# A change to a kernel

A Trainium2 kernel in raw Bass for eight cores. Each change is traced through the code before it is run; then its result is given, and at the end why.

## The inputs

From the reference program:

~~~python
D_MODEL = 2048
BATCH = 8
SEQ = 2048
DEPTH = 1
CHUNK = 64
SUB_CHUNK = 16
N_SUB = CHUNK // SUB_CHUNK
A_HEADS = 8
A_HEAD_DIM = 128
A_WIDTH = A_HEADS * A_HEAD_DIM
B_HEADS = 4
B_KEY_DIM = 128
B_VAL_DIM = 256
B_KEY_WIDTH = B_HEADS * B_KEY_DIM
B_VAL_WIDTH = B_HEADS * B_VAL_DIM
GK_RANK = 16
GATE_LOGIT_NORMALIZER = 16.0
IN_WIDTH = 4 * A_WIDTH + 2 * B_KEY_WIDTH + 2 * B_VAL_WIDTH + GK_RANK + 2 * D_MODEL
FFN_HIDDEN = -(-(8 * D_MODEL) // (3 * 256)) * 256
N_MOD = 6
EPS = 1e-6
kernel_name = "hgrn2_gla_parallel_hybrid_adaln"
def setup_inputs(seed: int = 0) -> dict:
    key = jax.random.key(seed)
    ks = jax.random.split(key, 20)
    D, L = D_MODEL, DEPTH
    def nrm(k, shape, s):
        return jax.random.normal(k, shape, jnp.float32) * s
    return {
        "x": nrm(ks[0], (BATCH, SEQ, D), 1.0),
        "c": nrm(ks[1], (BATCH, D), 1.0),
        "w_ada": nrm(ks[2], (L, D, N_MOD * D), 0.5 * D ** -0.5),
        "b_ada": nrm(ks[3], (L, N_MOD * D), 0.01),
        "norm1_w": 1.0 + nrm(ks[4], (L, D), 0.02),
        "w_in": nrm(ks[5], (L, D, IN_WIDTH), D ** -0.5),
        "w_gk2": nrm(ks[6], (L, GK_RANK, B_KEY_WIDTH), GK_RANK ** -0.5),
        "b_gk2": nrm(ks[7], (L, B_KEY_WIDTH), 0.01),
        "lb_param": nrm(ks[8], (L + 1, A_WIDTH), 0.5),
        "a_norm_w": 1.0 + nrm(ks[9], (L, A_HEAD_DIM), 0.02),
        "b_norm_w": 1.0 + nrm(ks[10], (L, B_VAL_DIM), 0.02),
        "w_up_a": nrm(ks[11], (L, A_WIDTH, D), A_WIDTH ** -0.5),
        "w_up_b": nrm(ks[12], (L, B_VAL_WIDTH, D), B_VAL_WIDTH ** -0.5),
        "w_o": nrm(ks[13], (L, D, D), D ** -0.5),
        "norm2_w": 1.0 + nrm(ks[14], (L, D), 0.02),
        "w_ffn_in": nrm(ks[15], (L, D, 2 * FFN_HIDDEN), D ** -0.5),
        "w_ffn_out": nrm(ks[16], (L, FFN_HIDDEN, D), FFN_HIDDEN ** -0.5),
        "final_norm_w": 1.0 + nrm(ks[17], (D,), 0.02),
    }
~~~

## The kernel

This version passes the check below. Parts that the changes do not touch are left out, as marked.

~~~python
import numpy as np
import concourse.bass as bass
import concourse.mybir as mybir
from concourse.bass_utils import run_bass_kernel_spmd
from contextlib import ExitStack
F32 = mybir.dt.float32
BF16 = mybir.dt.bfloat16
AF = mybir.ActivationFunctionType
ALU = mybir.AluOpType
D = 2048
T = 2048
ST = 1024
NST = T // ST
EPS = 1e-6
KB = 1024
NSLOT = 10
# ... lines 17 to 19 left out
SM_NF = 128
# ... lines 21 to 27 left out
HEADS = [('B', 0), ('A', 0), ('A', 1), ('B', 1), ('A', 2), ('A', 3), ('B', 2), ('A', 4), ('A', 5), ('B', 3), ('A', 6), ('A', 7)]
NSTEP = {'A': 8, 'B': 12, 'C': 8}
TAIL = {
    'A': [['T1'], ['A0', 'KV0'], ['A1'], ['O00', 'KV1'], ['N0'], ['O10'], ['N1'], []],
    'B': [['A0', 'KV0'], ['A1'], ['O00'], ['O01', 'KV1'], ['N0'], ['O10'], ['O11'], ['N1']],
# ... lines 33 to 40 stand in the diff
        mine = steps.setdefault(at, [])
        for _ in range(parts):
            if n % 4 == 0 and n > 0:
                mine.append(('turn', blk + n // 4 - 1))
            mine.append(('part', blk + n // 4, n % 4))
# ... lines 46 to 56 stand in the diff
class Count:
    def __init__(self, h, name):
# ... lines 59 to 62 left out
    def up(self, key=None, by=1):
        self.n += by
        if key is not None:
            self.marks[key] = self.n
        return by
    def at(self, key):
        return self.marks.get(key, 1) if Count.counting else self.marks[key]
# ... lines 70 to 73 left out
        self.at = {}
class NoIns:
    def then_inc(self, sem, by=1):
        return self
class NoEngine:
    def wait_ge(self, sem, value):
        return None
    def matmul(self, *a, **k):
        return NoIns()
    def transpose(self, *a, **k):
        return NoIns()
    def activation(self, *a, **k):
        return NoIns()
# ... lines 87 to 90 left out
    def scalar_tensor_tensor(self, *a, **k):
        return NoIns()
# ... lines 93 to 98 left out
    def dma_start(self, *a, **k):
        return NoIns()
def build_nc():
    nc = bass.Bass("TRN2", target_bir_lowering=False, dynamic_dma_scratch_size=4096)
    def din(name, shape):
        return nc.dram_tensor(name, list(shape), F32, kind="ExternalInput").ap()
# ... lines 105 to 117 left out
    outT = nc.dram_tensor("outT", [16, 128, T], F32, kind="ExternalOutput").ap()
    es = ExitStack()
    with es:
# ... lines 121 to 124 left out
        PBb = es.enter_context(nc.psum_tensor("PB", [128, 4096], F32))
        def mem(base, off, n, dt, parts=128):
            size = n * (2 if dt == BF16 else 4)
            ap = base[0:parts, off // 4:(off + size) // 4]
# ... lines 129 to 132 left out
            return mem(R23b, off, n, dt, parts)
        def cs(off, n, dt, parts=128):
# ... lines 135 to 140 stand in the diff
        cm = cs(o, 512, F32); o += 2048
        m2 = cs(o, 512, BF16); o += 1024
        ident = cs(o, 128, BF16); o += 256
        ones = cs(o, 128, BF16); o += 256
        smalls = cs(o, NSM, F32); o += 768
        mod = cs(o, 96, F32); o += 384
# ... lines 147 to 163 left out
        def sm(c0, n=1):
            return smalls[:, c0:c0 + n]
        hT = [r1(kc * 2048, 1024, BF16) for kc in range(16)]
        yT = [r1(32 * KB + c * 2048, 1024, BF16) for c in range(16)]
        xres = [r23(58 * KB + fc * 4096, 1024, F32) if fc < 8 else r1(32 * KB + (fc - 8) * 4096, 1024, F32) for fc in range(16)]
# ... lines 169 to 180 left out
        actT = [r23(Wb + j * 2048, 1024, BF16) for j in range(12)]
        sg = r23(54 * KB, 1024, F32)
        sqG = [r23(0, 1024, BF16), r23(2 * KB, 1024, BF16)]
        rsG = F5
# ... lines 185 to 211 left out
        class SevenLong:
            def __init__(self, kh, keeps):
# ... lines 214 to 225 left out
                B = {name: (lambda k, n, lo=lo, hf=hf: chunks(lo + k, n, hf))
# ... lines 227 to 252 left out
        def vt_of(i, ec, b, parts=slice(0, 128)):
            S = set_of(i)
# ... lines 255 to 271 left out
        def bank(b):
            return PBb[:, b * 512:(b + 1) * 512]
        pt_bf = PBb[:, 2048:2560].bitcast(BF16)
        pq = PBb[:, 2048:3072]
        pr = PBb[:, 3072:4096]
        B_T, B_A, B_S, B_O = 4, 5, 6, 7
        def sem(name):
            return Count(es.enter_context(nc.semaphore(name)), name)
        full_pd = [sem(f"product_full_{i}") for i in range(2)]
# ... lines 281 to 283 left out
        pe_sq = sem("squares_added")
        pe_ada = sem("modulation_part_done")
        act_small = sem("scalar_smalls_done")
        act_sq = sem("squares_written")
        act_norm = sem("norm_root_done")
# ... lines 289 to 300 left out
        dve_out = sem("output_scaled")
        product7 = sem("part_product_done")
        act_seven = sem("part_read_by_scalar")
        dve_seven = sem("part_read_by_vector")
# ... lines 305 to 310 left out
        osem = [es.enter_context(nc.semaphore(f"output_stored_{i}")) for i in range(16)]
        csem = {k: es.enter_context(nc.semaphore(f"constant_landed_{k}")) for k in ('cm', 'm2', 'ident', 'smalls', 'wgk2', 'wgkl', 'm128', *EARLY)}
        pd = Uses()
# ... lines 314 to 326 left out
        ring = Ring()
        def pair_of(u):
            return (u % 4) // 2
        def level(u):
            return 2 * (u // 4) + u % 2 + 1
        def pd_use(key):
            u = pd.n
            pd.n += 1
            pd.at[key] = u
            return u
# ... lines 337 to 340 left out
        def pd_ap(key, n=512):
            c = (spare[key] if key in spare else pd.at[key] % 4) * 512
            return PBb[:, c:c + n]
# ... lines 344 to 349 left out
        def wait_evicted(e, key):
            if key in spare:
                wait_bank_read(e, spare[key], key)
            else:
                u = pd.at[key]
                e.wait_ge(free_pd[pair_of(u)].h, level(u))
        def read_of(key):
            return free[spare[key]] if key in spare else free_pd[pair_of(pd.at[key])]
# ... lines 358 to 371 left out
        def slot_ap(key, n, dt=BF16):
            return mem(WRb, ring.at.get(key, (0, 1))[0] * 4096, n, dt)
        def wait_loaded(e, key):
            i, turn = ring.at.get(key, (0, 1))
            e.wait_ge(wsem[i], 16 * turn)
# ... lines 377 to 380 left out
        def wait_pair_free(e, u):
            wait_left(e, pair_of(u))
            if u >= 4 and u % 2 == 0:
                e.wait_ge(free_pd[pair_of(u)].h, 2 * (u // 4))
        def pe_half(e, key, wkey, chunks, hf, each=None, width=128):
            u = pd_use(key)
            p = pair_of(u)
            wait_pair_free(e, u)
            wait_loaded(e, wkey)
            w = slot_ap(wkey, 2048)
            out = bank(u % 4)
            nk = len(chunks)
            for kc in range(nk):
                if each is not None:
                    each(kc)
                ins = e.matmul(out, w[:, kc * 128:(kc + 1) * 128], H(chunks[kc], hf), start=(kc == 0), stop=(kc == nk - 1))
            ins.then_inc(full_pd[p].h, full_pd[p].up(key))
# ... lines 398 to 452 left out
        def pe_squares(e, src, acc, key, first, last, halves=(0, 1)):
            for hf in halves:
                ins = e.matmul(bank(acc + hf), ones, H(src, hf), start=first, stop=last)
            ins.then_inc(pe_sq.h, pe_sq.up(key))
# ... lines 457 to 520 left out
        def pe_values(e, s, i, part):
# ... lines 522 to 527 left out
            for b in range(2):
                at = (2 * part + b) * 128
                for kc in range(16):
                    w = slot_ap(('v%d' % (kc // 8), s, i), 2048)[:, kc % 8 * 256:kc % 8 * 256 + 256]
                    ins = e.matmul(bank(u % 4)[:, b * 256:b * 256 + 256], hT[kc][:, at:at + 128], w, start=kc == 0, stop=kc == 15)
            ins.then_inc(full_pd[p].h, full_pd[p].up(key))
        def pe_transposes(e, src, key):
            bank_use(B_T, key)
            wait_bank_free(e, B_T)
            for b in range(8):
                ins = e.transpose(pt_bf[:, b * 128:(b + 1) * 128], src[:, b * 128:(b + 1) * 128], ident)
            ins.then_inc(full[B_T].h, full[B_T].up(key))
        def pe_step(e, s, i, step):
            kind, h = HEADS[i]
            S = set_of(i)
            dv, ne, C, nch = geom(i)
            if step in ('V0', 'V1'):
                ec = int(step[1])
# ... lines 546 to 551 stand in the diff
                hf = int(step[1])
                bank_use(B_A, (step, s, i))
# ... lines 554 to 559 left out
                for j in range(4):
                    b = 4 * hf + j
                    ins = e.matmul(bank(B_A)[:, j * 128:(j + 1) * 128], S.P[:, b * 128:(b + 1) * 128], S.Q[:, b * 128:(b + 1) * 128],
# ... lines 563 to 582 left out
            elif step[0] == 'O':
# ... lines 584 to 589 left out
                for j in range(4):
# ... lines 591 to 595 left out
                    for cc in range(npc):
                        ci = j * npc + cc
                        c0 = b * 128 + cc * C
                        ins = e.matmul(bank(B_A)[:, j * 128 + cc * C:j * 128 + cc * C + C],
# ... lines 600 to 602 left out
            elif step[0] == 'N':
# ... lines 604 to 608 left out
                for ec in range(ne):
                    ins = e.matmul(bank(nb), ones, S.SQ[ec], start=(ec == 0), stop=(ec == ne - 1))
                ins.then_inc(full[nb].h, full[nb].up((step, s, i)))
        def kv_place(C, c, ci):
            if C == 64:
# ... lines 614 to 621 stand in the diff
                e.wait_ge(csem['ident'], 16)
                pe_gk_low(e, s)
# ... lines 624 to 626 left out
            for i, (kind, h) in enumerate(HEADS):
# ... lines 628 to 639 left out
        def pe_merge(e, s):
# ... lines 641 to 655 left out
            for fc in range(2, 16):
                pe_seven(e, ('m', s, fc), ('m', s, fc - 1) if fc > 2 else None, ('ma', s, fc), ('mb', s, fc), seven_m, act_seven, fc == 2)
# ... lines 658 to 667 stand in the diff
                if step[0] == 'turn':
                    bank_use(B_O, ('turn', blk))
                    wait_bank_free(e, B_O)
                    wait_bank_read(e, B_S, ('ada', blk))
                    pe_ada_turn(e, blk, bank(B_O), full[B_O], ('turn', blk))
                else:
                    kq = step[2]
                    if kq == 0:
                        bank_use(B_S, ('ada', blk))
                        wait_bank_free(e, B_S)
                    pe_ada_part(e, blk, kq, B_S * 512, full[B_S], ('ada', blk))
        def act_ada_steps(e, steps):
            for step in steps:
                if step[0] == 'turn':
                    blk = step[1]
                    e.wait_ge(full[B_S].h, full[B_S].at(('ada', blk)))
                    e.activation(out=row_of(blk), in_=bank(B_S), func=AF.Copy).then_inc(free[B_S].h, free[B_S].up())
        def dve_ada_steps(e, steps):
            for step in steps:
                if step[0] == 'turn':
                    blk = step[1]
                    e.wait_ge(full[B_O].h, full[B_O].at(('turn', blk)))
                    dve_turn(e, blk, bank(B_O)[:, 0:4], free[B_O])
                    if blk == 19:
                        wait_bank_read(e, B_O, ('turn', blk))
                        e.scalar_tensor_tensor(out=a2, in0=mod[:, 64:80], scalar=1.0, in1=sm(SM_N2, 16), op0=ALU.add, op1=ALU.mult).then_inc(
                            dve_mod.h, dve_mod.up('a2'))
        def load_ada_steps(e, steps):
            for step in steps:
                if step[0] == 'part':
                    _, blk, kq = step
                    load(e, ('ada', blk, kq), w_ada_d[blk * 4 + kq], 2048, pe_ada if kq < 3 else full[B_S],
                         ('ada', blk, kq) if kq < 3 else ('ada', blk))
# ... lines 701 to 798 left out
            def ahead():
                for k in pull:
                    if k == 0:
                        wait_banks_67(e)
                    add_input()
                    if k < 16:
                        todo.append(k)
                    return
# ... lines 807 to 829 left out
        def plain_quarter(s, q):
            return q == 3 and s + 1 < NST
# ... lines 832 to 849 left out
        def pe_fo_two(e, s, q):
# ... lines 851 to 858 left out
            for hf in (1, 0):
                for kc, row in enumerate(rows):
                    ins = e.matmul(bank(u[hf] % 4), w[:, kc * 128:(kc + 1) * 128], H(row, hf), start=kc == 0, stop=kc == len(rows) - 1)
# ... lines 862 to 868 left out
        def pairs_left(keys):
            first = (pd.n % 4) // 2
            odd = keys[-1] if len(keys) % 2 == 0 else keys[-2]
            left[first] = [(dve_seven, (odd, 'x12b'))]
            left[1 - first] = [(dve_seven, (odd, 'x21')), (dve_seven, (keys[-1], 'x21'))]
        def pe_fo(e, s, q):
            pe_fo_two(e, s, q)
            e.wait_ge(act_norm.h, act_norm.at(('rsD', s, 1)))
            for n in range(7):
# ... lines 878 to 902 stand in the diff
            def turn(n):
# ... lines 904 to 906 left out
                wait_bank_read(e, B_S, ('ada', blk))
                pe_ada_turn(e, blk, bank(B_O), full[B_O], ('turn', blk))
            def add_chunks(g):
                for part in range(4):
# ... lines 911 to 915 left out
                    for c in range(4 * g, 4 * g + 4):
# ... lines 917 to 922 left out
                        for b in range(2):
                            at = (2 * part + b) * 128
                            ins = e.matmul(pd_ap(key)[:, b * 256:b * 256 + 256], hT[c][:, at:at + 128], w, start=c == 0 and b == 0, stop=c == 15,
                                           skip_group_check=True)
# ... lines 927 to 959 left out
        def act_rsqrt(e, dst, src, n, key):
            e.activation(out=dst, in_=src, func=AF.Ln, bias=EPS, scale=1.0 / n).then_inc(act_norm.h, act_norm.up())
            e.wait_ge(act_norm.h, act_norm.n)
            e.activation(out=dst, in_=dst, func=AF.Exp, scale=-0.5).then_inc(act_norm.h, act_norm.up(key))
# ... lines 964 to 966 left out
        def act_front_part(e, s, i, slot):
            kind, h = HEADS[i]
            S = set_of(i)
# ... lines 970 to 1048 left out
        def act_step(e, s, i, step):
            S = set_of(i)
# ... lines 1051 to 1097 left out
        def act_merge(e, s):
# ... lines 1099 to 1109 left out
            def gates7(fc):
# ... lines 1111 to 1122 left out
                e.wait_ge(dve_seven.h, dve_seven.at((key, 'c21')))
                e.activation(out=plain('mb', 0, fc), in_=seven_bank(key, 2), func=AF.Sigmoid).then_inc(act_seven.h, act_seven.up((key, 'c21')))
                e.wait_ge(dve_seven.h, dve_seven.at((key, 'c12')))
# ... lines 1126 to 1129 left out
                for step in TAIL['A'][slot]:
                    act_step(e, s, 11, step)
# ... lines 1132 to 1141 stand in the diff
        def act_out(e, s):
            def square(fc):
                if fc >= 2:
                    e.wait_ge(pe_sq.h, pe_sq.at(('o', s, fc - 2, 1)))
                out_written(e, s, fc, 1)
                e.activation(out=sqD[fc % 2], in_=xres[fc], func=AF.Square).then_inc(act_sq.h, act_sq.up(('o', s, fc, 1)))
            for n, fc in enumerate(OUT7):
                key = ('o7', s, fc)
                A, _, B = (bank(b) for b in out_set.get(key, (0, 0, 0)))
# ... lines 1151 to 1160 left out
            for hf in range(2):
                for fc in range(OUT_LAST, 16):
                    two = (fc - 2, 1) if hf == 0 and fc < OUT_LAST + 2 else (fc - 2, hf) if fc >= OUT_LAST + 2 else (14 + fc % 2, 0)
# ... lines 1164 to 1186 left out
        def act_ffn(e, s):
# ... lines 1188 to 1218 left out
            two = iter(range(17, 33)) if s + 1 < NST else iter(())
            def ahead(parts):
                for k in parts:
                    if k < 16:
                        wait_loaded(e, ('x', s + 1, 0, k))
                        e.activation(out=slot_ap(('x', s + 1, 0, k), 1024), in_=slot_ap(('x', s + 1, 0, k), 1024, F32), func=AF.Square).then_inc(act_sq.h, act_sq.up(('n', k)))
                    elif k == 16:
                        e.wait_ge(pe_sq.h, pe_sq.at(('n', 15)))
                        act_rsqrt(e, pr, pr, D, ('rsN', s + 1))
                    else:
                        c = k - 17
                        e.wait_ge(dve_x.h, dve_x.at(('n', c)))
                        e.activation(out=hT[c], in_=slot_ap(('x', s + 1, 1, c), 1024, F32), func=AF.Identity, bias=col(mod, c),
                                     scale=col(a1, c)).then_inc(act_h.h, act_h.up(('h', s + 1, c)))
                    return
            for q in range(4):
                for j in range(3 if q == 0 else 0, GROUP[q]):
                    if q == 0 and s == 0:
                        act_ada_steps(e, ADA_FFN.get(j, ()))
                    gate7(G0[q] + j)
                    if takes_input(q, j):
# ... lines 1240 to 1250 stand in the diff
                else:
                    act_fo_last(e, s)
            if s + 1 < NST:
                act_gk_low(e, s + 1)
                e.wait_ge(pe_sq.h, pe_sq.at(('g', s, 15)))
                act_rsqrt(e, rsG, pq, D, ('rsG', s))
        def wait_seed(e, n, plain, pairs):
            if n < 2:
                wait_evicted(e, (*plain, n, 1))
            else:
                e.wait_ge(dve_seven.h, dve_seven.at(((pairs, *plain[1:], 2 * n - 2 if n > 2 else 4), 'x21')))
        def act_fo_seed(e, s, q, n):
            key = ('fo7', s, q, 2 + 2 * n)
            A, _, B = (bank(b) for b in out_set.get(key, (0, 0, 0)))
            wait_seed(e, n, ('fo', s, q), 'fo7')
            e.wait_ge(product7.h, product7.at((key, 'P1')))
            e.activation(out=B, in_=A, func=AF.Copy).then_inc(act_seven.h, act_seven.up((key, 'seed')))
        def act_fo_last(e, s):
            def square(fc):
                if fc >= 2:
# ... lines 1271 to 1302 stand in the diff
            e.activation(out=condw.rearrange("p (k w) -> p k w", w=32)[:, :, 0:1], in_=sm(SM_CT, 16).rearrange("p (k o) -> p k o", o=1),
# ... lines 1304 to 1310 left out
            e.activation(out=nanw, in_=sm(SM_ANW), func=AF.Identity, scale=-1.0).then_inc(act_small.h, act_small.up('nanw'))
            e.activation(out=nbgk, in_=sm(SM_BGK, 4), func=AF.Identity, scale=-1.0).then_inc(act_small.h, act_small.up('nbgk'))
            e.wait_ge(act_small.h, act_small.n)
            def row(n):
# ... lines 1315 to 1349 left out
        def dve_front_part(e, s, i, slot):
            kind, h = HEADS[i]
            S = set_of(i)
# ... lines 1353 to 1400 left out
        def dve_decayed(e, s, i, C):
            S = set_of(i)
# ... lines 1403 to 1414 left out
        def dve_step(e, s, i, step):
            S = set_of(i)
# ... lines 1417 to 1421 left out
            elif step[:2] == 'KV':
# ... lines 1423 to 1433 left out
                for ci in range(nch):
# ... lines 1435 to 1437 left out
                    ins = e.scalar_tensor_tensor(out=state(ci + 1), in0=state(ci), scalar=col(S.ebl, c), in1=bank(bk)[:, sl * dv:(sl + 1) * dv],
# ... lines 1439 to 1450 left out
        def dve_norm(e, s, i, hf):
            kind, h = HEADS[i]
            S = set_of(i)
            ne = geom(i)[1]
            for ec in range(ne):
                e.wait_ge(act_tail.h, act_tail.at(('rstd', s, i, hf)))
                dve_self(e, dve_y)
                e.tensor_tensor(out=t_t, in0=o_sb[ec if ne > 1 else hf], in1=rstd_t, op=ALU.mult).then_inc(dve_y.h, dve_y.up())
                dve_self(e, dve_y)
                wait_evicted(e, ('g%d' % ec, s, i, 1))
                nw = nanw if kind == 'A' else col(sm(SM_BNW, 2), ec)
# ... lines 1462 to 1476 stand in the diff
                        for step in TAIL[HEADS[i - 1][0]][slot] if slot < 8 else ():
                            dve_step(e, s, i - 1, step)
                            if step[0] == 'N':
                                due.append((i - 1, int(step[1])))
                    if s == 0 and (i, slot - 1) in ADA_AT:
# ... lines 1482 to 1538 left out
        def dve_merge(e, s):
# ... lines 1540 to 1547 left out
            def up(name, fc):
                for hf in range(2):
                    dst = H(Fw[2 * (fc % 3) + (name == 'ub')], hf)
                    if fc < 2:
                        wait_evicted(e, ('mb' if name == 'ub' else 'ma', s, fc, 1))
                    else:
                        e.wait_ge(act_seven.h, act_seven.at((('m', s, fc), 'c12')))
                    key = (name, s, fc, hf)
                    e.wait_ge(full[4 + hf].h, full[4 + hf].at(key))
                    e.tensor_tensor(out=dst, in0=bank(4 + hf), in1=dst, op=ALU.mult).then_inc(free[4 + hf].h, free[4 + hf].up())
# ... lines 1558 to 1580 left out
            for fc in range(2, 16):
                dve_gates7(e, s, fc)
                if fc > 2:
                    up('ub', fc - 1)
# ... lines 1585 to 1596 stand in the diff
                wait_product(e, ('o', s, fc, 1))
                key = ('o', s, fc, 0)
                e.wait_ge(xsem[fc], 16 * (s + 1))
                e.scalar_tensor_tensor(out=xres[fc], in0=pd_ap(key, 1024), scalar=gt, in1=xres[fc], op0=ALU.mult, op1=ALU.add).then_inc(
                    read_of(key).h, read_of(key).up(by=2))
            else:
# ... lines 1603 to 1605 left out
                e.scalar_tensor_tensor(out=H(xres[fc], hf), in0=pd_ap(key), scalar=gt, in1=H(xres[fc], hf), op0=ALU.mult, op1=ALU.add).then_inc(
# ... lines 1607 to 1619 left out
        def dve_seven_add(e, X, key, nxt, gate, wait_x, between=None):
# ... lines 1621 to 1649 left out
        def dve_fo(e, s, q):
            X, first = seven_l[q], ('fo7', s, q, 2)
            def make(name):
                for out, a, b, op in X.make[name]:
                    ins = e.tensor_tensor(out=out, in0=a, in1=b, op=op)
                ins.then_inc(dve_sum.h, dve_sum.up((first, name)))
                e.wait_ge(dve_sum.h, dve_sum.at((first, name)))
            def whole(fc):
# ... lines 1658 to 1660 left out
                e.scalar_tensor_tensor(out=xres[fc], in0=pd_ap(key, 1024), scalar=col(mod, 80 + fc), in1=xres[fc], op0=ALU.mult, op1=ALU.add).then_inc(
                    read_of(key).h, read_of(key).up(by=2))
            e.wait_ge(dve_seven.h, dve_seven.n)
# ... lines 1664 to 1667 left out
                dve_s(e, first, *weights_of(first), X, name)
            wait_product(e, ('fo', s, q, 1, 0))
# ... lines 1670 to 1676 stand in the diff
                dve_seven_add(e, X, key, nxt, 80, lambda f: dve_gated(e, s, q, f), (lambda: whole(1)) if n == 0 else None)
        def dve_gated(e, s, q, fc):
# ... lines 1679 to 1702 stand in the diff
                norm2_at[('dve', s, hf)] = k + 1
                if 1 <= k <= 16:
                    c = k - 1
                    if c == 0:
                        e.wait_ge(act_norm.h, act_norm.at(('rsD', s, hf)))
# ... lines 1708 to 1710 left out
                    e.tensor_tensor(out=tmE[c % 4], in0=H(xres[c], hf), in1=H(rsD, hf), op=ALU.mult).then_inc(dve_res.h, dve_res.up(('tm', s, hf, c)))
        def dve_ffn(e, s):
# ... lines 1713 to 1774 left out
            def ahead():
                for c in pull:
                    if c == 0:
                        e.wait_ge(act_norm.h, act_norm.at(('rsN', s + 1)))
                    wait_loaded(e, ('x', s + 1, 1, c))
                    xc = slot_ap(('x', s + 1, 1, c), 1024, F32)
                    e.tensor_tensor(out=xc, in0=xc, in1=pr, op=ALU.mult).then_inc(dve_x.h, dve_x.up(('n', c)))
                    return
            for q in range(4):
                for j in range(3 if q == 0 else 0, GROUP[q]):
                    pair7(G0[q] + j, j == 0 or G0[q] + j == 3, j == GROUP[q] - 1)
                    if q == 0 and s == 0:
# ... lines 1787 to 1807 stand in the diff
            e.memset(one_f, 1.0).then_inc(dve_small.h, dve_small.up('ones'))
# ... lines 1809 to 1811 left out
            e.tensor_tensor(out=lbt, in0=sm(SM_LB0, 8), in1=sm(SM_LB1, 8), op=ALU.subtract).then_inc(dve_small.h, dve_small.up('lbt'))
            e.wait_ge(act_small.h, act_small.at('fsc'))
            e.tensor_tensor(out=fof, in0=lb, in1=fsc, op=ALU.add).then_inc(dve_small.h, dve_small.up('fof'))
# ... lines 1815 to 1858 left out
        def load(e, key, src, n, sem_, last, dt=BF16):
            i = ring.take(key)
            if ring.user[i] is not None:
                c, k = ring.user[i]
                e.wait_ge(c.h, c.at(k))
            e.dma_start(out=slot_ap(key, n, dt), in_=src).then_inc(wsem[i], 16)
            ring.user[i] = (sem_, last)
# ... lines 1866 to 1869 left out
        def load_tile(e, key, src, n=2048):
# ... lines 1871 to 1875 left out
        def gpsimd_program(e):
# ... lines 1877 to 1885 left out
            for s in range(NST):
                blk = 8
                for i, (kind, h) in enumerate(HEADS):
# ... lines 1889 to 1892 left out
                    for n, (name, at) in enumerate(tiles):
                        if s == 0 and i == 0 and name in EARLY:
                            continue
                        if kind == 'B' and name in ('v0', 'v1'):
                            last = ('vt', s, i, 3)
# ... lines 1898 to 1911 left out
                for fc in range(2, 16):
                    load_seven(e, ('ma', s, fc), w_in_d[56 + fc], ('m', s, fc))
                    load_seven(e, ('mb', s, fc), w_in_d[72 + fc], ('m', s, fc))
# ... lines 1915 to 1921 stand in the diff
                        load(e, ('o', s, fc), w_o_d[fc], 2048, product7, (('o7', s, fc // 2 * 2), 'P4'))
                    else:
                        load_tile(e, ('o', s, fc), w_o_d[fc])
                one = iter(range(17)) if s + 1 < NST else iter(())
                two = iter(range(17, 33)) if s + 1 < NST else iter(())
                def ahead(parts):
                    for k in parts:
                        if k < 16:
                            load(e, ('x', s + 1, 0, k), xT[k, :, (s + 1) * ST:(s + 2) * ST], 1024, pe_sq, ('n', k), F32)
                        elif k > 16:
                            c = k - 17
                            load(e, ('x', s + 1, 1, c), xT[c, :, (s + 1) * ST:(s + 2) * ST], 1024, act_h, ('h', s + 1, c), F32)
                        return
                for t in range(6):
                    load_tile(e, (('fg', 'fu')[t % 2], s, t // 2), w_fi_d[(t % 2) * 44 + t // 2])
# ... lines 1937 to 1946 stand in the diff
                        load_seven(e, ('fu', s, jj), w_fi_d[44 + jj], ('f', s, jj))
                        if takes_input(q, j):
                            ahead(one)
# ... lines 1950 to 1958 stand in the diff
                        else:
                            load(e, key, src, n, product7, (('fo7', s, q, fc // 2 * 2), 'P4'))
                        if plain_quarter(s, q):
                            ahead(two)
        def sync_program(e):
# ... lines 1964 to 1968 left out
            for s in range(NST):
                tok = slice(s * ST, (s + 1) * ST)
                e.wait_ge(product7.h, product7.at((('m', s, 15), 'P3')))
                for fc in range(8):
                    e.dma_start(out=xres[fc], in_=xT[fc, :, tok]).then_inc(xsem[fc], 16)
                for fc in range(8, 16):
                    if fc == 8:
# ... lines 1976 to 1992 stand in the diff
            pd.n = 0
            ring.clear()
# ... lines 1995 to 2028 left out
        two = tiles[40 + 2 * h:42 + 2 * h].reshape(2, 128, 16, 128).transpose(1, 2, 0, 3).reshape(128, 2, 8 * 256)
# ... lines 2030 to 2080 left out
~~~

## The check

Each version is built for the chip and then run in the instruction-level simulator with its race detector on. The run must end, and the outputs must be finite and agree with the reference within bounds. A version can fail by a data race, a semaphore race, a deadlock, NaN or inf, wrong values, a read of memory that it has not written, or a refusal by the build. The simulator fills memory that was never written with NaN and refuses most reads of bytes that still belong to an earlier tile.

## Change 1, to the kernel above

~~~diff
--- before.py
+++ after.py
@@ -33,8 +33,10 @@
 }
 OUT7 = [2, 4, 6, 8]
 OUT_LAST = 10
+FO_LAST = 8
+PARTS = [(0, 512), (512, 256), (768, 256)]
 NORM2 = [1, 3, 3, 3, 4, 4]
-ADA_AT = [(1, 0), (2, 4), (3, 8), (5, 0), (6, 4), (7, 4), (9, 0), (10, 0)]
+ADA_AT = [(1, 4), (2, 4), (3, 8), (4, 4), (5, 4), (6, 8), (7, 4), (8, 4), (9, 8), (10, 4)]
 def ada_steps(blk, counts):
     steps, n = {}, 0
     for at, parts in counts:
@@ -46,11 +48,13 @@
             n += 1
     mine.append(('turn', blk + n // 4 - 1))
     return steps
-ADA_MERGE = ada_steps(16, [(fc, 2) for fc in range(2, 8)] + [(fc, 1) for fc in range(8, 16)] + [(16, 0)])
+ADA_MERGE = ada_steps(18, [(fc, 1) for fc in range(3, 15)] + [(15, 0)])
 ADA_FFN = ada_steps(21, [(j, 2) for j in range(3, 8)] + [(8, 1), (9, 1), (10, 0)])
 GROUP = [12, 12, 10, 10]
 G0 = [0, 12, 24, 34]
 FEW = 6
+FINISH = [2, 3, 3, 0, 1, 1, 0, 1, 2, 2, 1, 0]
+FINAL = [5, 6, 7, 4, 0, 1, 2, 3, 8, 9, 10, 11, 12, 13, 14, 15]
 OPEN = [4, 0, 5, 1, 6, 2, 7, 3]
 EARLY = ['v0', 'v1', 'k']
 OWN = {'A': {6: ['V0']}, 'B': {10: ['K']}, 'C': {}}
@@ -135,6 +139,9 @@
             return mem(CSb, off, n, dt, parts)
         def H(t, hf):
             return t[:, hf * 512:hf * 512 + 512]
+        def part_of(t, n):
+            lo, width = PARTS[n]
+            return t[:, lo:lo + width]
         def col(t, c):
             return t[:, c:c + 1]
         o = 0
@@ -546,6 +553,8 @@
                 wait_evicted(e, ('v%d' % ec, s, i, 1))
                 pe_transposes(e, S.V[ec], (step, s, i))
             elif step in ('T1', 'K'):
+                if i == 0 and s > 0:
+                    e.wait_ge(act_norm.h, act_norm.at(('rsG', s - 1)))
                 e.wait_ge(dve_front.h, dve_front.at(('kd', s, i, 1)))
                 pe_transposes(e, S.KD, ('K', s, i))
             elif step[0] == 'A':
@@ -614,8 +623,6 @@
                 return (B_S, B_O)[c % 2], ci // 2, c // 2, 64 * (c % 2), 64
             return (B_S, B_O)[ci // 2], ci % 2, c, 0, 128
         def pe_heads(e, s):
-            if s > 0:
-                e.wait_ge(act_norm.h, act_norm.at(('rsG', s - 1)))
             if s == 0:
                 e.wait_ge(csem['wgkl'], 16)
                 e.wait_ge(csem['wgk2'], 16)
@@ -658,10 +665,10 @@
                 if fc > 2:
                     back(fc - 1)
                 if s == 0:
-                    pe_ada_steps(e, ADA_MERGE[fc])
+                    pe_ada_steps(e, ADA_MERGE.get(fc, ()))
             back(15)
             if s == 0:
-                pe_ada_steps(e, ADA_MERGE[16])
+                pe_ada_steps(e, ADA_MERGE.get(16, ()))
         def pe_ada_steps(e, steps):
             for step in steps:
                 blk = step[1]
@@ -878,25 +885,41 @@
                 pe_fo_pair(e, s, q, n, (4, 5))
             pairs_left([('fo7', s, q, 2 + 2 * n) for n in range(7)])
         def pe_fo_squares(e, s, before):
-            for fc, hf in before:
-                key = ('g', s, fc, 1 if hf is None else hf)
+            for fc, part in before:
+                key = ('g', s, fc, 1 if part is None else part)
                 e.wait_ge(act_sq.h, act_sq.at(key))
-                pe_squares(e, sqG[fc % 2], B_T, key, fc == 0, fc == 15, halves=(0, 1) if hf is None else (hf,))
+                if part == 2 and fc == FO_LAST:
+                    e.wait_ge(act_norm.h, act_norm.at(('sums', s)))
+                sq = sqG[fc % 2]
+                for out, src in [(H(pq, hf), H(sq, hf)) for hf in range(2)] if part is None else [(sums_of(part), part_of(sq, part))]:
+                    ins = e.matmul(out, ones, src, start=fc == 0, stop=True, skip_group_check=fc > 0)
+                ins.then_inc(pe_sq.h, pe_sq.up(key))
         def pe_fo_last(e, s):
             pe_fo_two(e, s, 3)
             wait_banks_67(e)
             before = [(0, None), (1, None)]
-            for n in range(4):
+            for n in range(3):
                 pe_fo_pair(e, s, 3, n, (6, 7))
                 pe_fo_squares(e, s, before)
                 before = [(2 + 2 * n, None), (3 + 2 * n, None)]
-            pairs_left([('fo7', s, 3, 2 + 2 * n) for n in range(4)])
-            for hf in range(2):
-                for fc in range(OUT_LAST, 16):
-                    pe_half(e, ('fo', s, 3, fc, hf), ('fo', s, 3, fc), actT[0:GROUP[3]], hf)
+            pairs_left([('fo7', s, 3, 2 + 2 * n) for n in range(3)])
+            for part in range(3):
+                for fc in range(FO_LAST, 16):
+                    pe_fo_part(e, s, fc, part)
                     pe_fo_squares(e, s, before)
-                    before = [(fc, hf)]
+                    before = [(fc, part)]
             pe_fo_squares(e, s, before)
+        def pe_fo_part(e, s, fc, part):
+            key = ('fo', s, 3, fc, part)
+            u = pd_use(key)
+            p = pair_of(u)
+            wait_pair_free(e, u)
+            wait_loaded(e, ('fo', s, 3, fc))
+            w = slot_ap(('fo', s, 3, fc), 2048)
+            rows = actT[0:GROUP[3]]
+            for kc, row in enumerate(rows):
+                ins = e.matmul(pd_ap(key, PARTS[part][1]), w[:, kc * 128:(kc + 1) * 128], part_of(row, part), start=kc == 0, stop=kc == len(rows) - 1)
+            ins.then_inc(full_pd[p].h, full_pd[p].up(key))
         def tensor_program(e):
             e.wait_ge(dve_small.h, dve_small.at('ones'))
             e.wait_ge(act_small.h, act_small.at('cond'))
@@ -1132,10 +1155,10 @@
             sigmoid('mb', 1)
             for fc in range(2, 16):
                 if s == 0:
-                    act_ada_steps(e, ADA_MERGE[fc])
+                    act_ada_steps(e, ADA_MERGE.get(fc, ()))
                 gates7(fc)
             if s == 0:
-                act_ada_steps(e, ADA_MERGE[16])
+                act_ada_steps(e, ADA_MERGE.get(16, ()))
         def act_p1(e, key, dst):
             e.wait_ge(product7.h, product7.at((key, 'P1')))
             e.activation(out=dst, in_=seven_bank(key, 0), func=AF.Copy).then_inc(act_seven.h, act_seven.up((key, 'p1')))
@@ -1240,11 +1263,11 @@
                         ahead(one)
                 if plain_quarter(s, q):
                     for fc in range(16):
+                        ahead(two)
                         if fc >= 2:
                             e.wait_ge(pe_sq.h, pe_sq.at(('g', s, fc - 2)))
                         wait_evicted(e, ('fo', s, 3, fc, 1))
                         e.activation(out=sqG[fc % 2], in_=xres[fc], func=AF.Square).then_inc(act_sq.h, act_sq.up(('g', s, fc)))
-                        ahead(two)
                 elif q < 3:
                     for n in range(7):
                         act_fo_seed(e, s, q, n)
@@ -1271,32 +1294,37 @@
                     e.wait_ge(pe_sq.h, pe_sq.at(('g', s, fc - 2, 1)))
                 fo_written(e, s, fc, 1)
                 e.activation(out=sqG[fc % 2], in_=xres[fc], func=AF.Square).then_inc(act_sq.h, act_sq.up(('g', s, fc, 1)))
-            for n in range(4):
+            for n in range(3):
                 if n == 0:
                     square(0)
                 act_fo_seed(e, s, 3, n)
                 square(2 * n if n > 0 else 1)
                 if n > 0:
                     square(2 * n + 1)
-            square(8)
-            square(9)
-            for hf in range(2):
-                for fc in range(OUT_LAST, 16):
-                    two = (fc - 2, 1) if hf == 0 and fc < OUT_LAST + 2 else (fc - 2, hf) if fc >= OUT_LAST + 2 else (14 + fc % 2, 0)
-                    e.wait_ge(pe_sq.h, pe_sq.at(('g', s, *two)))
-                    fo_written(e, s, fc, hf)
-                    e.activation(out=H(sqG[fc % 2], hf), in_=H(xres[fc], hf), func=AF.Square).then_inc(act_sq.h, act_sq.up(('g', s, fc, hf)))
-                    if hf == 1 and fc == OUT_LAST:
-                        e.wait_ge(pe_sq.h, pe_sq.at(('g', s, 15, 0)))
-                        act_rsqrt(e, H(rsG, 0), bank(B_T), D, ('rsG', s, 0))
-            e.wait_ge(pe_sq.h, pe_sq.at(('g', s, 15, 1)))
-            act_rsqrt(e, H(rsG, 1), bank(B_T + 1), D, ('rsG', s, 1))
-        def fo_written(e, s, fc, hf):
-            if 2 <= fc < OUT_LAST:
+            square(FO_LAST - 2)
+            square(FO_LAST - 1)
+            for part in range(3):
+                for fc in range(FO_LAST, 16):
+                    e.wait_ge(pe_sq.h, pe_sq.at(('g', s, fc - 2, part if fc >= FO_LAST + 2 else 1)))
+                    wait_evicted(e, ('fo', s, 3, fc, part))
+                    e.activation(out=part_of(sqG[fc % 2], part), in_=part_of(xres[fc], part), func=AF.Square).then_inc(act_sq.h, act_sq.up(('g', s, fc, part)))
+                    if part > 0 and fc == FO_LAST:
+                        act_root(e, s, part - 1)
+                    if part == 0 and fc == FO_LAST + 2:
+                        e.wait_ge(dve_seven.h, dve_seven.at((('fo7', s, 3, FO_LAST - 2), 'x21')))
+                        e.activation(out=sums_of(2), in_=part_of(pq, 2), func=AF.Copy).then_inc(act_norm.h, act_norm.up(('sums', s)))
+            act_root(e, s, 2)
+        def sums_of(part):
+            return part_of(pq, part) if part < 2 else bank(B_S)[:, 0:PARTS[2][1]]
+        def act_root(e, s, part):
+            e.wait_ge(pe_sq.h, pe_sq.at(('g', s, 15, part)))
+            act_rsqrt(e, part_of(rsG, part), sums_of(part), D, ('rsG', s, part))
+        def fo_written(e, s, fc, part):
+            if 2 <= fc < FO_LAST:
                 key = ('fo7', s, 3, fc // 2 * 2)
                 e.wait_ge(dve_seven.h, dve_seven.at((key, 'x12b' if fc % 2 == 0 else 'x21')))
             else:
-                wait_evicted(e, ('fo', s, 3, fc, 1 if fc < 2 else hf))
+                wait_evicted(e, ('fo', s, 3, fc, 1 if fc < 2 else part))
         def scalar_program(e):
             e.wait_ge(csem['smalls'], 16)
             e.wait_ge(dve_small.h, dve_small.at('ones'))
@@ -1462,15 +1490,25 @@
                 y = yT[h] if kind == 'A' else yT[8 + 2 * h + ec]
                 e.scalar_tensor_tensor(out=H(y, hf), in0=t_t, scalar=nw, in1=H(S.G[ec], hf), op0=ALU.mult, op1=ALU.mult).then_inc(
                     dve_y.h, dve_y.up(('y', s, i, hf, ec)))
+        def dve_whole(e, s, fc):
+            if fc == FINAL[0]:
+                e.wait_ge(act_norm.h, act_norm.at(('rsG', s)))
+            wait_evicted(e, ('fo', s, 3, fc, 1))
+            e.scalar_tensor_tensor(out=xres[fc], in0=xres[fc], scalar=sm(SM_NF + fc), in1=rsG, op0=ALU.mult, op1=ALU.mult).then_inc(
+                dve_out.h, dve_out.up(('out', s, fc)))
         def dve_heads(e, s):
             blk = 8
             due = []
+            ends = iter(FINAL)
             for i, (kind, h) in enumerate(HEADS):
                 for slot in range(NSTEP[kind]):
-                    if s > 0 and i == 1 and slot == 0:
-                        for k in range(16):
+                    if s > 0 and i == 1 and slot in (0, 4):
+                        for k in FINAL[0:4] if slot == 0 else FINAL[4:16]:
                             e.wait_ge(osem[k], 16 * s)
                     dve_front_part(e, s, i, slot)
+                    if s > 0 and i == 0:
+                        for fc in [next(ends) for _ in range(FINISH[slot])]:
+                            dve_whole(e, s - 1, fc)
                     while due:
                         dve_norm(e, s, *due.pop(0))
                     if i > 0:
@@ -1585,12 +1623,12 @@
                     up('ua', fc - 1)
                     merged(fc - 1)
                 if s == 0:
-                    dve_ada_steps(e, ADA_MERGE[fc])
+                    dve_ada_steps(e, ADA_MERGE.get(fc, ()))
             up('ub', 15)
             up('ua', 15)
             merged(15)
             if s == 0:
-                dve_ada_steps(e, ADA_MERGE[16])
+                dve_ada_steps(e, ADA_MERGE.get(16, ()))
         def dve_out_part(e, s, fc, hf):
             gt = col(mod, 32 + fc)
             if fc < 2:
@@ -1670,7 +1708,7 @@
             make('T1')
             dve_s(e, first, *weights_of(first), X, 'S2')
             make('T4')
-            last = 7 if q < 3 else 4
+            last = 7 if q < 3 else (FO_LAST - 2) // 2
             for n in range(last):
                 key = ('fo7', s, q, 2 + 2 * n)
                 nxt = ('fo7', s, q, 4 + 2 * n) if n + 1 < last else ('f', s, G0[q + 1]) if q < 3 else None
@@ -1679,24 +1717,23 @@
             if s == 0 and q == 0 and fc % 4 == 0:
                 wait_bank_read(e, B_O, ('turn', 20 + fc // 4))
         def dve_fo_last(e, s):
-            due = [(fc, 0) for fc in range(16)]
-            for hf in range(2):
-                for fc in range(OUT_LAST, 16):
-                    key = ('fo', s, 3, fc, hf)
+            due = [(fc, part) for part in range(3) for fc in range(16)]
+            for part in range(3):
+                for fc in range(FO_LAST, 16):
+                    key = ('fo', s, 3, fc, part)
                     wait_product(e, key)
-                    e.scalar_tensor_tensor(out=H(xres[fc], hf), in0=pd_ap(key), scalar=col(mod, 80 + fc), in1=H(xres[fc], hf), op0=ALU.mult, op1=ALU.add).then_inc(
-                        read_of(key).h, read_of(key).up())
-                    if hf == 1 and fc >= OUT_LAST + 2:
-                        for _ in range(2 if fc < 15 else 0):
-                            dve_finish(e, s, *due.pop(0))
-            for fc, hf in due + [(fc, 1) for fc in range(16)]:
-                dve_finish(e, s, fc, hf)
-        def dve_finish(e, s, fc, hf):
+                    e.scalar_tensor_tensor(out=part_of(xres[fc], part), in0=pd_ap(key, PARTS[part][1]), scalar=col(mod, 80 + fc), in1=part_of(xres[fc], part),
+                                           op0=ALU.mult, op1=ALU.add).then_inc(read_of(key).h, read_of(key).up())
+                    if part > 0 and FO_LAST + 2 <= fc < 15:
+                        dve_finish(e, s, *due.pop(0))
+            for fc, part in due:
+                dve_finish(e, s, fc, part)
+        def dve_finish(e, s, fc, part):
             if fc == 0:
-                e.wait_ge(act_norm.h, act_norm.at(('rsG', s, hf)))
-            fo_written(e, s, fc, hf)
-            e.scalar_tensor_tensor(out=H(xres[fc], hf), in0=H(xres[fc], hf), scalar=sm(SM_NF + fc), in1=H(rsG, hf), op0=ALU.mult, op1=ALU.mult).then_inc(
-                dve_out.h, dve_out.up(('out', s, fc, hf)))
+                e.wait_ge(act_norm.h, act_norm.at(('rsG', s, part)))
+            fo_written(e, s, fc, part)
+            e.scalar_tensor_tensor(out=part_of(xres[fc], part), in0=part_of(xres[fc], part), scalar=sm(SM_NF + fc), in1=part_of(rsG, part),
+                                   op0=ALU.mult, op1=ALU.mult).then_inc(dve_out.h, dve_out.up(('out', s, fc, part)))
         def dve_norm2(e, s, hf, n):
             for _ in range(n):
                 k = norm2_at.get(('dve', s, hf), 0)
@@ -1787,21 +1824,15 @@
                         dve_ada_steps(e, ADA_FFN.get(j, ()))
                 if plain_quarter(s, q):
                     for fc in range(16):
+                        ahead()
                         wait_product(e, ('fo', s, q, fc, 1))
                         key = ('fo', s, q, fc, 0)
                         e.scalar_tensor_tensor(out=xres[fc], in0=pd_ap(key, 1024), scalar=col(mod, 80 + fc), in1=xres[fc], op0=ALU.mult, op1=ALU.add).then_inc(
                             read_of(key).h, read_of(key).up(by=2))
-                        ahead()
                 else:
                     dve_fo(e, s, q)
                     if q == 3:
                         dve_fo_last(e, s)
-            if s + 1 < NST:
-                e.wait_ge(act_norm.h, act_norm.at(('rsG', s)))
-                for fc in range(16):
-                    wait_evicted(e, ('fo', s, 3, fc, 1))
-                    e.scalar_tensor_tensor(out=xres[fc], in0=xres[fc], scalar=sm(SM_NF + fc), in1=rsG, op0=ALU.mult, op1=ALU.mult).then_inc(
-                        dve_out.h, dve_out.up(('out', s, fc)))
         def vector_program(e):
             e.memset(ones, 1.0).then_inc(dve_small.h, dve_small.up())
             e.memset(condw, 0.0).then_inc(dve_small.h, dve_small.up())
@@ -1915,7 +1946,7 @@
                     if fc > 2:
                         back(fc - 1)
                     if s == 0:
-                        load_ada_steps(e, ADA_MERGE[fc])
+                        load_ada_steps(e, ADA_MERGE.get(fc, ()))
                 back(15)
                 for fc in range(16):
                     if 2 <= fc < OUT_LAST:
@@ -1937,10 +1968,10 @@
                 for q in range(4):
                     for j in range(3 if q == 0 else 0, GROUP[q]):
                         jj = G0[q] + j
-                        if q > 0 and j == 3:
+                        if q > 0 and j == 2:
                             for i in range(FEW, NSLOT):
                                 ring.user[i] = (product7, (('fo7', s, q - 1, 14), 'P4'))
-                            ring.size = NSLOT
+                            ring.size, ring.next = NSLOT, FEW
                         elif j == GROUP[q] - 2 and not plain_quarter(s, q):
                             ring.size = FEW
                         load_seven(e, ('fg', s, jj), w_fi_d[jj], ('f', s, jj))
@@ -1950,9 +1981,15 @@
                         elif q == 0 and s == 0:
                             load_ada_steps(e, ADA_FFN.get(jj, ()))
                     for fc in range(16):
+                        if q == 3 and fc == FO_LAST + 4 and not plain_quarter(s, q):
+                            for i in range(FEW, NSLOT):
+                                ring.user[i] = (product7, (('fo7', s, q, FO_LAST - 2), 'P4'))
+                            ring.size, ring.next = NSLOT, FEW
                         key = ('fo', s, q, fc)
                         src, n = w_fo_d[fc, :, G0[q] * 128:(G0[q] + GROUP[q]) * 128], GROUP[q] * 128
-                        if plain_quarter(s, q) or fc == 0 or (q == 3 and fc >= OUT_LAST):
+                        if q == 3 and fc >= FO_LAST and not plain_quarter(s, q):
+                            load(e, key, src, n, full_pd[pair_of(pd.at[(*key, 2)])], (*key, 2))
+                        elif plain_quarter(s, q) or fc == 0:
                             load_tile(e, key, src, n)
                         elif fc == 1:
                             load(e, key, src, n, full_pd[pair_of(pd.at[(*key, 0)])], (*key, 0))
@@ -1976,17 +2013,16 @@
                         e.wait_ge(full[5].h, full[5].at(('ua', s, 15, 1)))
                     e.dma_start(out=xres[fc], in_=xT[fc, :, tok]).then_inc(xsem[fc], 16)
                 if s + 1 < NST:
-                    for fc in range(16):
+                    for fc in FINAL:
                         e.wait_ge(dve_out.h, dve_out.at(('out', s, fc)))
                         e.dma_start(out=outT[fc, :, tok], in_=xres[fc]).then_inc(osem[fc], 16)
                 else:
-                    for hf in range(2):
-                        part = slice(s * ST + hf * 512, s * ST + hf * 512 + 512)
+                    for part, (lo, width) in enumerate(PARTS):
                         for fc in range(16):
-                            e.wait_ge(dve_out.h, dve_out.at(('out', s, fc, hf)))
-                            e.dma_start(out=outT[fc, :, part], in_=H(xres[fc], hf)).then_inc(osem[fc], 16)
+                            e.wait_ge(dve_out.h, dve_out.at(('out', s, fc, part)))
+                            e.dma_start(out=outT[fc, :, s * ST + lo:s * ST + lo + width], in_=part_of(xres[fc], part)).then_inc(osem[fc], 16)
             for fc in range(16):
-                e.wait_ge(osem[fc], 16 * (NST + 1))
+                e.wait_ge(osem[fc], 16 * (NST + 2))
         def programs(pe, act, dve, pool, sp):
             for c in every:
                 c.n = 0
~~~

### Trace

1. Hunks in order.
- Constants: `FO_LAST = 8`, three column parts 512/256/256, `ADA_AT` with ten entries, `ADA_MERGE` from block 18, `FINISH`, `FINAL`.
- `part_of` slices columns.
- The `rsG` wait leaves the head of `pe_heads` for the `T1`/`K` step of head 0.
- `ADA_MERGE[...]` becomes `.get`, on PE, ACT, DVE and Pool.
- `pe_fo_squares`, `pe_fo_last`, `pe_fo_part`: three seven-pairs, then 3 x 8 plain products; part 2's sums go to bank 6.
- ACT: `ahead(two)` moves earlier; `act_fo_last` runs by part, with a PSUM copy and `act_root`.
- DVE: `dve_whole` moves the s=0 final scaling into head 0 of s=1; the `osem` waits split between slots 0 and 4 of head 1; `dve_fo_last` runs by part; `ahead()` moves earlier.
- Pool: the ring regrows at j == 2 with `ring.next = FEW`, and again at fc == 12.
- Sync: stores in `FINAL` order or by part; final wait `NST + 2`.

2. Modulation counts. The heads cover blocks 8 to 17. Merge: fc 3..14 with one part each is 12 parts, so blocks 18, 19, 20; at fc=7 the turn of 18 precedes part 0 of 19, and `(15, 0)` puts the last turn at 20. The FFN starts at 21, which agrees. `if blk == 19` in `dve_ada_steps` is still met in the merge. Every new head place is slot 4 of an A head or slot 8 of a B head, kinds already present as (2,4), (7,4), (3,8), including an A head after a B head.

3. Can the turn at fc=15 block? PE has issued seven 15 and `back(14)`, then waits for ACT's read of bank 6. ACT does that read before `gates7(15)`, needing only full B_S of block 20, produced at fc=14. No cycle.

4. Bank map of the last normalisation. `pq` is columns 2048..3071, banks 4 and 5. Part 0 is bank 4, part 1 is bank 5 columns 0..255, and part 2 begins as bank 5 columns 256..511. Would ACT's root of part 1 collide with PE writing part 2? `sums_of(2)` is `bank(B_S)[:, 0:256]`, bank 6. Root 0 reads bank 4 while PE writes bank 5; root 1 reads bank 5 while PE writes bank 6.

5. The copy itself: `e.activation(out=sums_of(2), in_=part_of(pq, 2), func=AF.Copy)` at part 0, fc=10. ACT has waited for `('g', s, 8, 0)`. PE order is pairs with squares 0-1, 2-3, 4-5, then fo 8 followed by squares 6, 7, then fo 9 followed by (8,0), so all bank 5 sums are in. PE next writes bank 5 for (8,1), which waits on an `act_sq` issued after the copy on the strict-FIFO ACT queue. Both operands are fp32 PSUM, legal for ACT. Bank 6's DVE readers are covered by the `x21` wait, and ACT had also waited for DVE's evict of fo 10.

6. Does PE add onto copied data? Part 2 uses `start=fc == 0`, false for fc 8..15. The Trainium skill's PSUM page says ACT writes leave `has_written` alone, and a matmul without `first_mm` adds where the bit is set. `pe_fo_pair(e, s, 3, n, (6, 7))` assigns banks 6 and 7 to products of the even pairs, n=0 and n=2. If those products fill the bank's columns as the 512-wide products do, bits 0..255 are set; `act_fo_seed` relies on the same property. The matmul lines of the pair are left out. PE's wait on `('sums', s)` orders copy before add.

7. Squares buffers: ACT at fc=8, any part, waits for `('g', 6, 1)`, the whole-row key made by `1 if part is None`; at fc=10, part 1, it waits for (8,1). Parts are disjoint columns, so no overwrite.

8. Products: 8 x 3 = 24 `pd_use` calls, one increment each through `read_of(key).up()`, matching `level(u)`. `pairs_left` with 3 keys picks `keys[-2]`, index 1, an odd index as with 7 keys (5) or 4 keys (3).

9. DVE finish at part 1, fc=10 waits for rsG part 0. ACT makes it after square (8,1), which needs only DVE's evict of (8,1), already issued. PE's squares (15,0) follow product (8,1). Finishes per part: fc 10..14, five each; the remaining 38 run afterwards. Total 48, which matches three stores for each of 16 rows. Stores: one for s=0 plus three is 4 = `NST + 2`.

10. Ring in the last quarter: fo 8..11 take four consecutive slots of six. At fc=12 next is 6, so fo 12..15 take 6..9, after `P4` of fo7 key 6. Eight tiles stay resident through part 2, released by `(*key, 2)`, which `full_pd.up(key)` marks. Fo 8 replaces an earlier row's tile, so no circular wait. For q > 0 at j=2, loads wait for `P4` of fo7 14, whose weights were issued earlier. After the regrow in q=2 or 3 of s=1, twelve loads would bring next to 8 when the size falls to 6; whether `take` reduces it first is left out.

11. Plain quarter: ACT now writes `hT[c]` before waiting for fo's evict. Could PE still read `hT` for the gates? ACT waits for `dve_x` `('n', c)`, which DVE issues after its last `pair7`; DVE combining that pair's products puts PE's reads before it. The pair's body is left out. Pool issues x after each fo tile, and fo fc needs slots from about five trips earlier, so DVE taking x first closes no cycle.

12. Moved finish. `FINISH` sums to 16 over 12 slots, and `FINAL` names each row once. DVE waits for `('rsG', s)`, made by ACT before its heads. Sync then stores; DVE waits for rows 5, 6, 7, 4 (r23 74..90 KiB) at head 1 slot 0, the rest at slot 4. First y write: `N0` of a B tail is appended in slot 4 and `dve_norm` runs in slot 5, writing `yT[8]` at r1 48 KiB, row 12's bytes, after the slot 4 waits.

13. PE wait moved: head 0 of s=1 has no tail, and its printed B_T user is `K` at slot 10, which now waits for rsG; `V0` belongs to A heads. DVE reads `rsG` (F5) until slot 10 of head 0. Whether a head 0 temporary shares F5, or an ACT write in head 1 touches rows 0..3 before DVE's slot 4, depends on layout lines left out.

14. Weighing: no printed line gives a fault. The riskiest new access is PE adding into bank 6 on copied sums, closed by `act_norm.at(('sums', s))` for order and by the earlier products for the bits. The residual risk is a race over F5 or the early reuse of row memory in head 1. A pass is the forecast.

Verdict before the run: it passes the check (chance of passing: 75 in 100).

### Result

The version passed the check. It also gave the right result on a Trainium2 chip.

## Why change 1 passed

A near version failed with a data race:

~~~text
PsumBankConflict: PSUM bank conflict (core 0): PE WRITE(PB) and the earlier Activation READ(PB) both use PSUM bank 5, partitions 0-31, and nothing orders them: the earlier instruction is Activation instruction #1330 and engine PE is only synchronized with Activation instructions through #1329.
Prior Instruction I-24902 : ACT Activation out=[dt.float32@R23_set+13824:[[24064, 128], [1, 256]]] in=[dt.float32@PB_set+2560:[[4096, 128], [1, 256]], 0.000001, 0.00048828125, 0] func=ActivationFunctionType.Ln  update:S[norm_root_done]++1
[cut]
~~~

From that version to this one:

~~~diff
--- before.py
+++ after.py
@@ -889,6 +889,8 @@
                 key = ('g', s, fc, 1 if part is None else part)
                 e.wait_ge(act_sq.h, act_sq.at(key))
+                if part == 2 and fc == FO_LAST:
+                    e.wait_ge(act_norm.h, act_norm.at(('sums', s)))
                 sq = sqG[fc % 2]
-                for out, src in [(H(pq, hf), H(sq, hf)) for hf in range(2)] if part is None else [(part_of(pq, part), part_of(sq, part))]:
+                for out, src in [(H(pq, hf), H(sq, hf)) for hf in range(2)] if part is None else [(sums_of(part), part_of(sq, part))]:
                     ins = e.matmul(out, ones, src, start=fc == 0, stop=True, skip_group_check=fc > 0)
                 ins.then_inc(pe_sq.h, pe_sq.up(key))
@@ -1309,8 +1311,13 @@
                     if part > 0 and fc == FO_LAST:
                         act_root(e, s, part - 1)
+                    if part == 0 and fc == FO_LAST + 2:
+                        e.wait_ge(dve_seven.h, dve_seven.at((('fo7', s, 3, FO_LAST - 2), 'x21')))
+                        e.activation(out=sums_of(2), in_=part_of(pq, 2), func=AF.Copy).then_inc(act_norm.h, act_norm.up(('sums', s)))
             act_root(e, s, 2)
+        def sums_of(part):
+            return part_of(pq, part) if part < 2 else bank(B_S)[:, 0:PARTS[2][1]]
         def act_root(e, s, part):
             e.wait_ge(pe_sq.h, pe_sq.at(('g', s, 15, part)))
-            act_rsqrt(e, part_of(rsG, part), part_of(pq, part), D, ('rsG', s, part))
+            act_rsqrt(e, part_of(rsG, part), sums_of(part), D, ('rsG', s, part))
         def fo_written(e, s, fc, part):
             if 2 <= fc < FO_LAST:
~~~

The easiest place to break is the last normalisation, where `act_root(e, s, 1)` reads the sums of part 1 while PE already adds squares of part 2. `PARTS` gives `(512, 256)` and `(768, 256)`, which are columns 0..255 and 256..511 of bank 5. ACT issues `act_root(e, s, part - 1)` right after the square of fc=8, and PE waits only for that square, so nothing orders PE's next writes after the root.

The near version kept part 2 in `part_of(pq, part)`. Its message names an ACT `Ln` over 256 columns at `PB_set+2560`, which is part 1, against a PE write in bank 5. PE was synchronised through #1329, likely the part 2 square, and the `Ln` is #1330.

`sums_of(2)` moves part 2 to `bank(B_S)`. The wait on `('sums', s)` orders PE after the copy, and the copy is issued before any square of part 1 lets PE write bank 5 again. The rule is the Trainium skill's PSUM page: two engines on one bank and quadrant collide even at disjoint columns. In the earlier kernel the halves filled separate banks, 4 and 5, so root 0 never met PE's writes.

The trace in hindsight. The forecast was right. Step 4 decided it, placing part 2 in bank 6 so that the root of part 1 reads bank 5 alone; step 5 ordered the copy. The recounts hold: 12 merge parts, 24 products, 10 finishes inside the loops and 38 after, four stores per row, `FINISH` summing to 16. Step 6 rested on left-out matmul lines for the written bits, step 10 on the unseen `take`, step 11 on the pair's body, step 13 on layout lines. The pass settles these doubts for the simulator's run; the chip's right result agrees.

To carry over. When a PSUM accumulation is split into narrower column parts that are finished at different times, check that no part being read by one engine shares a bank and quadrant with a part TensorE still adds to, unless a wait orders the two.
